# Reordering the per-head attention tasks and the convolution tail among the gate projections of the mixer

A Trainium2 kernel in Tile, reviewed for correctness before it was run.

## The reference

~~~python
import jax, jax.numpy as jnp
from jax import lax
import numpy as np
D_MODEL = 1024
BATCH = 1
SEQ = 256
DEPTH = 2
DEC_BATCH = 8
DEC_SEQ = 8
PAST_LEN = 2048
PAGE_SIZE = 128
N_META = 16
GLA_HEADS = 4
GLA_DK = D_MODEL // 2 // GLA_HEADS
GLA_DV = D_MODEL // GLA_HEADS
GLA_KEY = GLA_HEADS * GLA_DK
GLA_VAL = GLA_HEADS * GLA_DV
GATE_RANK = 16
GATE_TAU = 16.0
CHUNK = 64
CONV_CH = D_MODEL
CONV_WIDTH = 31
D_FF = 2816
EPS = 1e-6
SPLITS = (GLA_KEY, GLA_KEY, GLA_VAL, GLA_VAL, GATE_RANK, 2 * CONV_CH, D_MODEL, D_MODEL)
D_IN = GLA_KEY * 2 + GLA_VAL * 2 + GATE_RANK + 2 * CONV_CH + 2 * D_MODEL
kernel_name = "gla_conformer_conv_macaron_decode_step"
def rmsnorm(x, g):
    xf = x.astype(jnp.float32)
    y = xf * lax.rsqrt(jnp.mean(xf * xf, axis=-1, keepdims=True) + EPS)
    return y.astype(x.dtype) * g
def swiglu(x, w_gate, w_up, w_down):
    return (jax.nn.silu(x @ w_gate) * (x @ w_up)) @ w_down
def gla_segment(q, k, v, loga, S0, chunk):
    B, L, H, dk = q.shape
    dv = v.shape[-1]
    n = L // chunk
    q = q.reshape(B, n, chunk, H, dk)
    k = k.reshape(B, n, chunk, H, dk)
    v = v.reshape(B, n, chunk, H, dv)
    loga = loga.reshape(B, n, chunk, H, dk)
    b = jnp.cumsum(loga, axis=2)
    b_last = b[:, :, -1:]
    q_t = q * jnp.exp(b)
    k_t = k * jnp.exp(-b)
    scores = jnp.einsum('bnchd,bnshd->bnhcs', q_t, k_t)
    mask = jnp.tril(jnp.ones((chunk, chunk), dtype=bool))
    scores = jnp.where(mask, scores, 0.0)
    o_intra = jnp.einsum('bnhcs,bnshv->bnchv', scores, v)
    decay = jnp.exp(b_last[:, :, 0])
    upd = jnp.einsum('bnshd,bnshv->bnhdv', k * jnp.exp(b_last - b), v)
    def step(S, xs):
        dec, u = xs
        return dec[..., None] * S + u, S
    S_fin, S_start = lax.scan(step, S0, (jnp.moveaxis(decay, 1, 0), jnp.moveaxis(upd, 1, 0)))
    S_start = jnp.moveaxis(S_start, 0, 1)
    o_inter = jnp.einsum('bnchd,bnhdv->bnchv', q_t, S_start)
    return (o_intra + o_inter).reshape(B, L, H, dv), S_fin
def mixer(x, S0, conv_buf, segments, w_in, w_decay_up, b_decay, gla_norm, w_dw, b_dw, conv_norm, w_pw, w_out):
    B, L, _ = x.shape
    proj = x @ w_in
    cuts = np.cumsum(SPLITS)[:-1].tolist()
    q, k, v, g, a_lr, glu, m_a, m_b = jnp.split(proj, cuts, axis=-1)
    f32 = jnp.float32
    q = q.astype(f32).reshape(B, L, GLA_HEADS, GLA_DK) * (GLA_DK ** -0.5)
    k = k.astype(f32).reshape(B, L, GLA_HEADS, GLA_DK)
    v = v.astype(f32).reshape(B, L, GLA_HEADS, GLA_DV)
    loga = (jax.nn.log_sigmoid((a_lr @ w_decay_up + b_decay).astype(f32)) / GATE_TAU).reshape(B, L, GLA_HEADS, GLA_DK)
    S = S0.astype(f32)
    outs = []
    start = 0
    for length, chunk in segments:
        sl = slice(start, start + length)
        o, S = gla_segment(q[:, sl], k[:, sl], v[:, sl], loga[:, sl], S, chunk)
        outs.append(o)
        start += length
    o = jnp.concatenate(outs, axis=1) if len(outs) > 1 else outs[0]
    o = o * lax.rsqrt(jnp.mean(o * o, axis=-1, keepdims=True) + EPS)
    o_gla = o.reshape(B, L, GLA_VAL).astype(x.dtype) * gla_norm * jax.nn.silu(g)
    a, ga = jnp.split(glu, 2, axis=-1)
    u = a * jax.nn.sigmoid(ga)
    up = jnp.concatenate([conv_buf.astype(u.dtype), u], axis=1)
    new_buf = up[:, -(CONV_WIDTH - 1):]
    c = lax.conv_general_dilated(up, w_dw[:, None, :].astype(up.dtype), window_strides=(1,), padding='VALID',
                                 dimension_numbers=('NWC', 'WIO', 'NWC'), feature_group_count=CONV_CH) + b_dw
    c = jax.nn.silu(rmsnorm(c, conv_norm))
    o_conv = c @ w_pw
    merged = jax.nn.sigmoid(m_a) * o_gla + jax.nn.sigmoid(m_b) * o_conv
    return merged @ w_out, S.astype(x.dtype), new_buf
def trunk(h, S_list, buf_list, segments, norm_ffn1, w_ffn1_gate, w_ffn1_up, w_ffn1_down, norm_mix, w_in,
          w_decay_up, b_decay, gla_norm, w_dw, b_dw, conv_norm, w_pw, w_out, norm_ffn2, w_ffn2_gate,
          w_ffn2_up, w_ffn2_down, norm_final):
    new_S, new_buf = [], []
    for l in range(DEPTH):
        h = h + 0.5 * swiglu(rmsnorm(h, norm_ffn1[l]), w_ffn1_gate[l], w_ffn1_up[l], w_ffn1_down[l])
        m, S, buf = mixer(rmsnorm(h, norm_mix[l]), S_list[l], buf_list[l], segments, w_in[l], w_decay_up[l],
                          b_decay[l], gla_norm[l], w_dw[l], b_dw[l], conv_norm[l], w_pw[l], w_out[l])
        h = h + m
        h = h + 0.5 * swiglu(rmsnorm(h, norm_ffn2[l]), w_ffn2_gate[l], w_ffn2_up[l], w_ffn2_down[l])
        new_S.append(S)
        new_buf.append(buf)
    return rmsnorm(h, norm_final), jnp.stack(new_S), jnp.stack(new_buf)
def setup_inputs(seed: int = 0) -> dict:
    key = jax.random.key(seed)
    ks = iter(jax.random.split(key, 32))
    f32 = jnp.float32
    def w(shape, fan_in):
        return jax.random.normal(next(ks), shape, f32) * (fan_in ** -0.5)
    def gain(shape):
        return jnp.ones(shape, f32) + 0.01 * jax.random.normal(next(ks), shape, f32)
    def small(shape, s):
        return s * jax.random.normal(next(ks), shape, f32)
    return {
        "x_prompt": jax.random.normal(next(ks), (BATCH, SEQ, D_MODEL), f32),
        "x_sample": jax.random.normal(next(ks), (DEC_BATCH, DEC_SEQ, D_MODEL), f32),
        "state_gla": jax.random.normal(next(ks), (DEPTH, DEC_BATCH, GLA_HEADS, GLA_DK, GLA_DV), f32),
        "cache_conv": 0.5 * jax.random.normal(next(ks), (DEPTH, DEC_BATCH, CONV_WIDTH - 1, CONV_CH), f32),
        "meta_tokens": jax.random.normal(next(ks), (N_META, D_MODEL), f32),
        "norm_ffn1": gain((DEPTH, D_MODEL)),
        "w_ffn1_gate": w((DEPTH, D_MODEL, D_FF), D_MODEL),
        "w_ffn1_up": w((DEPTH, D_MODEL, D_FF), D_MODEL),
        "w_ffn1_down": w((DEPTH, D_FF, D_MODEL), D_FF),
        "norm_mix": gain((DEPTH, D_MODEL)),
        "w_in": w((DEPTH, D_MODEL, D_IN), D_MODEL),
        "w_decay_up": w((DEPTH, GATE_RANK, GLA_KEY), GATE_RANK),
        "b_decay": small((DEPTH, GLA_KEY), 0.1),
        "gla_norm": gain((DEPTH, GLA_VAL)),
        "w_dw": w((DEPTH, CONV_WIDTH, CONV_CH), CONV_WIDTH),
        "b_dw": small((DEPTH, CONV_CH), 0.02),
        "conv_norm": gain((DEPTH, CONV_CH)),
        "w_pw": w((DEPTH, CONV_CH, D_MODEL), CONV_CH),
        "w_out": w((DEPTH, D_MODEL, D_MODEL), D_MODEL),
        "norm_ffn2": gain((DEPTH, D_MODEL)),
        "w_ffn2_gate": w((DEPTH, D_MODEL, D_FF), D_MODEL),
        "w_ffn2_up": w((DEPTH, D_MODEL, D_FF), D_MODEL),
        "w_ffn2_down": w((DEPTH, D_FF, D_MODEL), D_FF),
        "norm_final": gain((D_MODEL,)),
    }
def reference(x_prompt, x_sample, state_gla, cache_conv, meta_tokens, norm_ffn1, w_ffn1_gate, w_ffn1_up,
              w_ffn1_down, norm_mix, w_in, w_decay_up, b_decay, gla_norm, w_dw, b_dw, conv_norm, w_pw, w_out,
              norm_ffn2, w_ffn2_gate, w_ffn2_up, w_ffn2_down, norm_final):
    weights = (norm_ffn1, w_ffn1_gate, w_ffn1_up, w_ffn1_down, norm_mix, w_in, w_decay_up, b_decay, gla_norm,
               w_dw, b_dw, conv_norm, w_pw, w_out, norm_ffn2, w_ffn2_gate, w_ffn2_up, w_ffn2_down, norm_final)
    B = x_prompt.shape[0]
    dt = x_prompt.dtype
    meta = jnp.broadcast_to(meta_tokens[None].astype(dt), (B, N_META, D_MODEL))
    h_p = jnp.concatenate([meta, x_prompt], axis=1)
    S0_p = [jnp.zeros((B, GLA_HEADS, GLA_DK, GLA_DV), dt) for _ in range(DEPTH)]
    buf0_p = [jnp.zeros((B, CONV_WIDTH - 1, CONV_CH), dt) for _ in range(DEPTH)]
    seg_p = ((N_META, N_META), (x_prompt.shape[1], min(CHUNK, x_prompt.shape[1])))
    out_p, state_gla_prompt, cache_conv_prompt = trunk(h_p, S0_p, buf0_p, seg_p, *weights)
    y_prompt = out_p[:, N_META:]
    L_s = x_sample.shape[1]
    S0_s = [state_gla[l] for l in range(DEPTH)]
    buf0_s = [cache_conv[l] for l in range(DEPTH)]
    y_sample, state_gla_sample, cache_conv_sample = trunk(x_sample, S0_s, buf0_s, ((L_s, L_s),), *weights)
    return (y_prompt, y_sample, state_gla_prompt, cache_conv_prompt, state_gla_sample, cache_conv_sample)
_first_inputs = setup_inputs
def setup_inputs(seed=0):
    import zlib
    import numpy as np
    out = dict(_first_inputs(seed))
    spreads = {}
    factors = {'norm_ffn1': 7.367,
     'norm_mix': 3.473,
     'gla_norm': 8.0,
     'b_dw': 3.17,
     'conv_norm': 8.0,
     'norm_ffn2': 8.0,
     'norm_final': 5.805}
    for name, (base, spread) in spreads.items():
        noise = np.random.default_rng([zlib.crc32(name.encode()), seed]).standard_normal(out[name].shape)
        drawn = base * np.exp(spread * noise) if base else spread * noise
        out[name] = __import__('jax').numpy.asarray(drawn.astype(out[name].dtype))
    for name, factor in factors.items():
        out[name] = (out[name] * factor).astype(out[name].dtype)
    return out
_narrow_inputs = setup_inputs
def setup_inputs(seed=0):
    out = dict(_narrow_inputs(seed))
    wider = {'gla_norm': 6.03, 'conv_norm': 12.0, 'norm_ffn2': 3.92, 'norm_final': 6.54}
    for name, times in wider.items():
        mean = out[name].mean()
        out[name] = (mean + times * (out[name] - mean)).astype(out[name].dtype)
    return out
_drawn_inputs = setup_inputs
def setup_inputs(seed=0):
    import zlib
    import numpy as np
    out = dict(_drawn_inputs(seed))
    spreads = {}
    factors = {}
    for name, (base, spread) in spreads.items():
        noise = np.random.default_rng([zlib.crc32(name.encode()), seed]).standard_normal(out[name].shape)
        drawn = base * np.exp(spread * noise) if base else spread * noise
        out[name] = __import__('jax').numpy.asarray(drawn.astype(out[name].dtype))
    for name, factor in factors.items():
        out[name] = (out[name] * factor).astype(out[name].dtype)
    return out
~~~

## The kernel before

This version passed the check below.

Parts that the change does not touch are left out, as marked.

~~~python
from contextlib import ExitStack
import numpy as np
import concourse.bass as bass
import concourse.tile as tile
from concourse import mybir
from concourse._compat import with_exitstack
F32 = mybir.dt.float32
F32R = mybir.dt.float32r
U32 = mybir.dt.uint32
AF = mybir.ActivationFunctionType
ALU = mybir.AluOpType
D = 1024
KB = D // 128
DEPTH = 2
META = 16
SEQ = 256
NS = 8
LS = 8
NSAMP = NS * LS
T = SEQ + NSAMP + META
TY = SEQ + NSAMP
TP = 384
PROMPT = META + SEQ
FF = 2816
FB = FF // 128
HEADS = 4
DK = 128
DV = 256
RANK = 16
TAPS = 31
HIST = TAPS - 1
EPS = 1e-6
TAU = 16.0
UP = HIST + PROMPT
US = HIST + LS
UW = UP + NS * US
CHUNK = 128
HALF = CHUNK // 2
NCH = SEQ // CHUNK
O_Q, O_K, O_V, O_G, O_LR = 0, 512, 1024, 2048, 3072
O_A = O_LR + RANK
O_GA = O_A + D
O_MA = O_GA + D
O_MB = O_MA + D
V_F1, V_MIX, V_GLA, V_CN, V_F2, V_BDW = 0, 16, 32, 48, 64, 80
V_FIN = 96
V_DW = 104
NV = V_DW + DEPTH * KB * TAPS
C_ID = 0
C_SEQ = 128
C_PLACE = C_SEQ + NS
TAIL = NSAMP + META
N_CUM = 2 * CHUNK + 2 * TAIL
NC_CONST = C_PLACE + NSAMP
V_WIDTH = (352, 344, 344)
V_OFF = (0, 336, 680)
def weight_plan():
    plan = []
    for l in range(DEPTH):
# ... lines 60 to 72 left out
        plan += [("dn", l, 2, i) for i in range(4 * KB)]
    return plan
DN_CUT = (0, 6, 11, 17, 22)
def piece_shape(kind, i):
    if kind == "dn":
        return DN_CUT[i % 4 + 1] - DN_CUT[i % 4], 128
    if kind == "v":
        return KB // 4, V_WIDTH[i // 4]
    return KB, 128
class Clocked:
    def __init__(self, eng, add):
        self.eng = eng
        self.add = add
    def __getattr__(self, name):
        fn = getattr(self.eng, name)
        def call(*args, **kw):
            out = kw["out"] if "out" in kw else args[0]
            n = 1
            for x in out.shape[1:]:
                n *= x
            self.add(n * {"reciprocal": 6.25}.get(name, 1.04) + 110.0)
            return fn(*args, **kw)
        return call
@with_exitstack
def trunk_kernel(ctx, tc, wts, x_in, vecs, consts, cumw, masks, wdecay, cache, state,
                 y_out, sp_out, ss_out, u_out):
    nc = tc.nc
    PE, ACT, POOL, SP = nc.tensor, nc.scalar, nc.gpsimd, nc.sync
# ... lines 101 to 103 left out
    DVE = Clocked(nc.vector, dve_time)
    def mm(out, a, b, start, stop, lanes=1):
        n = 1
        for x in b.shape[1:]:
            n *= x
        clock["pe"] += (n / 2.4 + 2.5) * (4 if b.dtype == F32 else 1) / lanes
        PE.matmul(out, a, b, start=start, stop=stop)
    cst = ctx.enter_context(tc.tile_pool(name="cst", bufs=1))
    wpool = ctx.enter_context(tc.tile_pool(name="wts", bufs=2))
    tmp = ctx.enter_context(tc.tile_pool(name="tmp", bufs=2))
    psum = ctx.enter_context(tc.tile_pool(name="psum", bufs=4, space=bass.MemoryType.PSUM))
    h = cst.tile([128, KB, T], F32, name="h")
    xh = cst.tile([128, KB, TP], F32R, name="xh")
    xl = cst.tile([128, KB, TP], F32R, name="xl")
    u = cst.tile([128, KB, UW], F32, name="u")
    vec = cst.tile([128, NV], F32, name="vec")
    con = cst.tile([128, NC_CONST], F32, name="con")
    msk = cst.tile([128, 3 * 128], U32, name="msk")
    ones_d = cst.tile([128, 128], F32, name="ones_d")
    ones_v = cst.tile([128, 128], F32, name="ones_v")
    eps = cst.tile([128, 1], F32, name="eps")
    one = cst.tile([128, 1], F32, name="one")
    scratch = cst.tile([128, 1], F32, name="scratch")
    probs = [cst.tile([128, 3, 128], F32, name=f"probs{i}") for i in range(2)]
# ... lines 128 to 130 left out
    def vcol(base, l, b, n=KB):
        return vec[:, base + l * n + b:base + l * n + b + 1]
    def bank(name, tag="mm", bufs=4):
        return psum.tile([128, 512], F32, tag=tag, name=name, bufs=bufs)
    def row(name, bufs=2, dt=F32):
        return tmp.tile([128, T], dt, tag=name, name=name, bufs=bufs)
    def grp(g):
        return slice(g * 128, (g + 1) * 128)
    class Weights:
        RAW = 4
        SPLIT = 5
        LEAD = 3
        def __init__(self):
# ... lines 144 to 147 left out
            self.split_to = 0
            self.at = -1
            self.off = [0]
            for kind, _, _, i in self.plan:
                nk, nw = piece_shape(kind, i)
                self.off.append(self.off[-1] + 128 * nk * nw)
        def load(self, upto):
            while self.loaded <= min(upto, len(self.plan) - 1):
                i = self.loaded
                nk, nw = piece_shape(self.plan[i][0], self.plan[i][3])
                t = wpool.tile([128, 1024], F32, tag="raw", name=f"raw{i}", bufs=self.RAW)
# ... lines 159 to 163 left out
        def parts(self, i, n):
            return (slice(0, n // 2), slice(n // 2, n)) if i == 0 else (slice(0, n),)
        def split(self, upto):
            while self.split_to <= min(upto, len(self.plan) - 1):
# ... lines 168 to 172 left out
                wh = wpool.tile([128, 1024], F32R, tag="wh", name=f"wh{i}", bufs=self.SPLIT)
                wl = wpool.tile([128, 1024], F32R, tag="wl", name=f"wl{i}", bufs=self.SPLIT)
                late = kind in ("gu", "dn", "out") or (kind == "pw" and piece < 3) or (off == O_MB and piece > 2)
                eng = DVE if late else POOL
                for cs in self.parts(i, nk * nw):
                    ACT.copy(wh[:, cs], raw[:, cs])
# ... lines 179 to 181 left out
        def use(self, kind):
            self.at += 1
            i = self.at
            assert self.plan[i][0] == kind, (self.plan[i], kind)
            self.split(i + self.LEAD)
            self.load(self.split_to + self.RAW - 1)
            return self.hl.pop(i)
    W = Weights()
    tasks = []
# ... lines 191 to 203 left out
    def settle(all_of_it=False):
        for item in sorted(due, key=lambda x: x[0]):
            if all_of_it or item[0] <= now[0]:
                due.remove(item)
                item[1]()
    def tick():
        now[0] += 1
        settle()
        task = tasks.pop(0) if tasks else None
        if task is not None:
            task()
        fill()
    def mm3(out, w, a, k, start, stop, n, wk=None):
        wk = k if wk is None else wk
        wh, wl = w[0][:, wk], w[1][:, wk]
        ah, al = a[0][:, k, 0:n], a[1][:, k, 0:n]
# ... lines 220 to 222 left out
    X = (xh, xl)
# ... lines 224 to 234 left out
    class Norm:
# ... lines 236 to 238 left out
        def add(self, src, n=T, eng=POOL):
            if self.sum is None:
                self.sum = tmp.tile([128, TP], F32, tag="ssum", name="ssum", bufs=2)
                POOL.memset(self.sum[:, n:TP], 0.0)
                ACT.activation(self.sum[:, 0:n], src, AF.Square)
            else:
                sq = row("sq", bufs=2)
                ACT.activation(sq[:, 0:n], src, AF.Square)
                eng.tensor_tensor(out=self.sum[:, 0:n], in0=self.sum[:, 0:n], in1=sq[:, 0:n], op=ALU.add)
        def rstd(self, ones, n=T):
            return self.inverse(self.mean_sqrt(ones, n), n)
        def add_last(self, src, n=T):
            self.last = row("sq", bufs=2)
            ACT.activation(self.last[:, 0:n], src, AF.Square)
        def mean_sqrt(self, ones, n=T):
# ... lines 254 to 258 left out
            ACT.activation(sd[:, 0:n], ps[:, 0:n], AF.Sqrt, bias=eps)
            return sd
        def inverse(self, sd, n=T):
            r = row("rstd", bufs=2)
            DVE.reciprocal(r[:, 0:n], sd[:, 0:n])
            return r
    def emit_x(b, gcol, norm, n=T, add=True):
        src = h[:, b, 0:n]
# ... lines 267 to 271 left out
    def ffn(norm, next_block, n=T, ready=KB - 1, aside=None):
        rstd = None
        with tc.tile_pool(name="ffn", bufs=1, reuse_waits="tile") as fp:
            ah = fp.tile([128, FB, T], F32R, name="act_hi")
            al = fp.tile([128, FB, T], F32R, name="act_lo")
            for j in range(FB):
# ... lines 278 to 282 left out
                if j == 0:
                    w1 = W.use("gu")
                    proj_pair(pg, pu, w0, w1, X, n, ready)
                    rstd = norm.rstd(ones_d, n)
                else:
                    proj(pg, w0, X, n)
                DVE.tensor_tensor(out=pg[:, 0:n], in0=pg[:, 0:n], in1=rstd[:, 0:n], op=ALU.mult)
# ... lines 290 to 309 left out
    def u_sample(b):
        return u[:, b, UP:UW].rearrange("p (s w) -> p s w", s=NS)
    def mixer(l, norm, next_block):
        last = l == DEPTH - 1
        n = TY if last else T
        skip = META if last else 0
        clock["pe"] = clock["dve"] = 0.0
        mx, gl, kx = ExitStack(), ExitStack(), ExitStack()
        mp = mx.enter_context(tc.tile_pool(name="mix", bufs=1, reuse_waits="tile"))
        gp = gl.enter_context(tc.tile_pool(name="gla", bufs=1, reuse_waits="tile"))
        kp = kx.enter_context(tc.tile_pool(name="key", bufs=1, reuse_waits="tile"))
        lah = mp.tile([128, 3, 512], F32R, tag="wg", name="lah")
        lal = mp.tile([128, 3, 512], F32R, tag="sb", name="lal")
        qt = gp.tile([128, HEADS, T], F32, name="qt")
        kt = gp.tile([128, HEADS, TP], F32, name="kt")
        kuT = gp.tile([128, HEADS, 3, DK], F32, name="kuT")
        v = gp.tile([128, 3, HEADS * DV], F32, name="v")
        qz = gp.tile([128, 2 * (128 + LS)], F32, name="qz")
        kz = gp.tile([128, DK], F32, name="kz")
        POOL.memset(qz, 0.0)
        POOL.memset(kz[0:64], 0.0)
        dec = gp.tile([128, HEADS, 2 * NCH + NS], F32, name="dec")
        rT = gp.tile([128, 3], F32, name="rT")
        alr = kp.tile([128, TP], F32R, name="alr")
        wds = kp.tile([128, 512], F32R, name="wds")
        wdec = kp.tile([128, 512], F32, tag="la", name="wdec", bufs=3)
        wdr = kp.tile([128, 512], F32R, tag="la", name="wdr", bufs=3)
        lr = kp.tile([128, 3, RANK], F32, name="lr")
        la = {}
        cum = kp.tile([128, N_CUM], F32R, name="cum")
        cumr = kp.tile([128, 512], F32, tag="la", name="cumr", bufs=3)
        lrs = kp.tile([128, 3, 128], F32, name="lrs")
        ku = kp.tile([128, HEADS, TP], F32, name="ku")
# ... lines 343 to 355 left out
        def conv_gen():
            for b in range(KB):
# ... lines 358 to 363 left out
                for i in range(TAPS):
                    wcol = vec[:, V_DW + (l * KB + b) * TAPS + i:V_DW + (l * KB + b) * TAPS + i + 1]
                    for o, src in ((acc[:, skip:PROMPT], u[:, b, skip + i:PROMPT + i]), (accs, us[:, :, i:i + LS])):
                        if i == 0:
                            DVE.tensor_scalar(out=o, in0=src, scalar1=wcol, scalar2=vcol(V_BDW, l, b),
                                              op0=ALU.mult, op1=ALU.add)
                        else:
                            DVE.scalar_tensor_tensor(out=o, in0=src, scalar=wcol, in1=o, op0=ALU.mult, op1=ALU.add)
                    if i == TAPS - 1:
# ... lines 373 to 390 left out
        def decay_z(g):
            pz[g] = bank("pz", *(("aux", 2) if g < 2 else ("mm", 4)))
            mm(pz[g], alr[:, grp(g)], wds, True, True)
            la[g] = kp.tile([128, 512], F32, tag="la", name="la", bufs=3)
# ... lines 395 to 406 left out
        def cumulate(out, hd, g):
            hs = slice(hd * DK, (hd + 1) * DK)
            m = cum[:, 0:2 * CHUNK] if g < NCH else cum[:, 2 * CHUNK:N_CUM]
            mm(out, lah[:, g, hs], m, True, False)
            mm(out, lal[:, g, hs], m, False, True)
# ... lines 412 to 431 left out
        def v_proj(i):
            nw = V_WIDTH[i]
            nv = nw - (RANK if i == 0 else 0)
            pv = [bank("pv", *(("aux", 2) if i == 0 and g < 2 else ("mm", 4))) for g in range(3)]
            def evict(g):
                if i == 0:
# ... lines 438 to 451 left out
        def glu_block(j):
            pa, pg = bank("pa"), bank("pga")
            w0 = W.use("glu")
            if j == 0:
# ... lines 456 to 461 left out
                sT = tmp.tile([128, 3], F32, tag="sT", name="sT", bufs=1)
                ACT.activation(sT, pt[:, 0:3], AF.Sqrt, bias=eps)
                DVE.reciprocal(rT, sT)
            else:
                proj(pg, w0, X)
            DVE.tensor_tensor(out=pg[:, :T], in0=pg[:, :T], in1=shared["rstd"], op=ALU.mult)
# ... lines 468 to 486 left out
        v_proj(0)
        at = {0: decay_lr, 20: decay_alr, 50: decay_exp, 54: decay_ln, 118: decay_end}
        for g in range(3):
            at.update({44 + g: lambda g=g: decay_z(g), 63 + 2 * g: lambda g=g: decay_min(g),
                       66 + 4 * g: lambda g=g: decay_split(g)})
        for hd in range(HEADS):
            at[82 + 5 * hd] = lambda hd=hd: decay_prompt(hd)
        at.update({103: lambda: decay_tail(0), 109: lambda: decay_tail(2)})
        tasks.extend([at.get(k) for k in range(119)])
        v_proj(1)
        v_proj(2)
        for j in range(3, KB):
            glu_block(j)
        assert not tasks
        for hd in range(HEADS):
            pq = bank("pq")
            proj(pq, W.use("in"), X, n)
            DVE.scalar_tensor_tensor(out=pq[:, 0:n], in0=pq[:, 0:n], scalar=DK ** -0.5, in1=rstd[:, 0:n],
                                     op0=ALU.mult, op1=ALU.mult)
            DVE.tensor_tensor(out=qt[:, hd, 0:n], in0=pq[:, 0:n], in1=qt[:, hd, 0:n], op=ALU.mult)
        def transposes(hd):
            pt = bank("ptr", "aux", 2)
            for g in range(3):
                PE.transpose(pt[:, grp(g)], ku[:, hd, grp(g)], ident)
                clock["pe"] += 108.0
            ACT.copy(kuT[:, hd], pt[:, :384].rearrange("p (g d) -> p g d", g=3))
            if hd == 0:
                ACT.copy(kz[64:128], pt[64:128, grp(2)])
        for hd in range(HEADS):
            pk = bank("pk")
            proj(pk, W.use("in"), X)
            DVE.tensor_tensor(out=pk[:, :T], in0=pk[:, :T], in1=rstd, op=ALU.mult)
            DVE.tensor_tensor(out=kt[:, hd, :T], in0=pk[:, :T], in1=kt[:, hd, :T], op=ALU.mult)
            DVE.tensor_tensor(out=ku[:, hd, :T], in0=pk[:, :T], in1=ku[:, hd, :T], op=ALU.mult)
            tasks.extend([None] * (7 if hd else 17) + [lambda hd=hd: transposes(hd)])
        def gate_block(b, fn, dst):
            pg = bank("pgate")
            proj(pg, W.use("in"), X, n)
            DVE.tensor_tensor(out=pg[:, 0:n], in0=pg[:, 0:n], in1=rstd[:, 0:n], op=ALU.mult)
            if dst is not None:
                ACT.activation(dst[:, b, 0:n], pg[:, 0:n], fn)
            else:
                s = row("gate", bufs=2)
                ACT.activation(s[:, 0:n], pg[:, 0:n], fn)
                POOL.tensor_tensor(out=wg[:, b, 0:n], in0=wg[:, b, 0:n], in1=s[:, 0:n], op=ALU.mult)
        wg = mp.tile([128, KB, T], F32, tag="wg", name="wg")
        sb = mp.tile([128, KB, T], F32, tag="sb", name="sb")
        gate_block(0, AF.Silu, wg)
        gate_block(1, AF.Silu, wg)
        gate_block(2, AF.Silu, wg)
        while tasks:
            tick()
        kx.close()
        hp = gl.enter_context(tc.tile_pool(name="heads", bufs=1, reuse_waits="tile"))
        s0 = {}
        def load_s0(i):
            if i < 2 * HEADS:
                t = hp.tile([128, NS // 2, DV], F32, tag="s0", name="s0", bufs=3)
                SP.dma_start(t, state[l, i // 2, i % 2])
                s0[i] = t
        for i in range(3):
            load_s0(i)
        def meta_keys(hd, eng=POOL):
            eng.tensor_copy(out=kz[64:128], in_=kuT[64:128, hd, 2])
        def scores(hd, st):
            ps = bank("sc")
            for g in range(3):
                e = min((g + 1) * 128, n)
                mm(ps[:, g * 128:e], kt[:, hd, grp(g)], qt[:, hd, g * 128:e], True, True)
            DVE.copy_predicated(probs[hd % 2].rearrange("p g c -> p (g c)")[:, :n], msk[:, :n], ps[:, :n])
        def prompt_state(hd, st, part):
            vs = slice(hd * DV, (hd + 1) * DV)
            pu = bank("upd", "aux", 2)
            if part == 0:
                sp = st["sp"] = hp.tile([128, 3, DV], F32, tag="sp", name="sp", bufs=1)
                mm(pu[:, 0:DV], kz, v[:, 2, vs], True, True)
                ACT.activation(sp[:, 0], pu[:, 0:DV], AF.Identity, scale=dec[:, hd, 1:2])
                return
            sp = st["sp"]
            for g in range(NCH):
                mm(pu[:, g * DV:(g + 1) * DV], kuT[:, hd, g], v[:, g, vs], True, True)
            for g in range(NCH):
                if g:
                    ACT.activation(sp[:, 2 * g], sp[:, 1], AF.Identity, scale=dec[:, hd, 2 * g + 1:2 * g + 2])
                DVE.scalar_tensor_tensor(out=sp[:, 1], in0=sp[:, 2 * g], scalar=dec[:, hd, 2 * g:2 * g + 1],
                                         in1=pu[:, g * DV:(g + 1) * DV], op0=ALU.mult, op1=ALU.add)
            SP.dma_start(sp_out[l, hd], sp[:, 1])
        def prompt_out(hd, st, vb):
            sp = st["sp"]
            pr = probs[hd % 2]
            o = st["o", vb] = bank("o")
            vs = slice(hd * DV + vb * 128, hd * DV + (vb + 1) * 128)
            ss = slice(vb * 128, (vb + 1) * 128)
            for g in range(NCH):
                mm(o[:, grp(g)], v[:, g, vs], pr[:, g], True, False)
                mm(o[:, grp(g)], sp[:, 2 * g, ss], qt[:, hd, grp(g)], False, True)
            mm(o[:, SEQ:n], v[:, 2, vs], pr[:, 2, 0:n - SEQ], True, False)
        def mask_ku(hd, st):
            km = st["km"] = hp.tile([64, NS, DK], F32, tag="km", name="km", bufs=1)
            src = kuT[0:64, hd, 2]
            POOL.tensor_tensor(out=km, in0=src.unsqueeze(1).to_broadcast([64, NS, DK]),
                               in1=seqm[0:64].unsqueeze(2).to_broadcast([64, NS, DK]), op=ALU.mult)
        def spread_q(hd):
            q5 = qz.rearrange("p (e x) -> p e x", e=2)[:, :, 0:128].rearrange("p e (j c) -> p e j c", c=32)
            POOL.tensor_copy(out=q5[:, :, :, 0:LS],
                             in_=qt[:, hd, SEQ:TY].rearrange("p (e j t) -> p e j t", e=2, t=LS))
        def sample_out(hd, st):
            po = bank("pso", "aux", 2)
            for e in range(2):
                for j in range(NS // 2):
                    c = 128 * e + 32 * j
                    mm(po[32 * j:32 * j + 32, 0:DV], qz[:, c:c + 32], s0[2 * hd + j // 2][:, 2 * (j % 2) + e],
                       e == 0, e == 1, 4)
            os = st["os"] = hp.tile([128, DV], F32, tag="os", name="os", bufs=1)
            ACT.copy(os, po[:, 0:DV])
        def sample_place(hd, st):
            for vb in range(2):
                mm(st["o", vb][:, SEQ:TY], st["os"][:, vb * 128:(vb + 1) * 128], place, False, True)
        def sample_state(hd, st, p):
            km = st["km"]
            pus = [bank("upds", "aux", 2) for _ in range(2)]
            for jj in range(2):
                for e in range(2):
                    r = slice(32 * e, 32 * e + 32)
                    mm(pus[e][:, jj * DV:(jj + 1) * DV], km[r, 4 * e + 2 * p + jj], v[r, 2, hd * DV:(hd + 1) * DV],
                       True, True, 2)
            t = s0.pop(2 * hd + p)
            for jj in range(2):
                for e in range(2):
                    i = 2 * jj + e
                    c = 2 * NCH + 4 * e + 2 * p + jj
                    DVE.scalar_tensor_tensor(out=t[:, i], in0=t[:, i], scalar=dec[:, hd, c:c + 1],
                                             in1=pus[e][:, jj * DV:(jj + 1) * DV], op0=ALU.mult, op1=ALU.add)
            later(4, lambda: SP.dma_start(ss_out[l, hd, p], t))
            later(12, lambda: load_s0(2 * hd + p + 3))
        def head_evict(hd, st):
            ot = st["ot"] = hp.tile([128, 2, T], F32, tag="ot", name="ot", bufs=1)
            st["n"] = Norm()
            for vb in range(2):
                ACT.copy(ot[:, vb, 0:n], st["o", vb][:, 0:n])
                st["n"].add(ot[:, vb, 0:n], n)
        def head_norm_a(hd, st):
            st["sd"] = st["n"].mean_sqrt(ones_v, n)
        def head_norm_b(hd, st):
            r = st["n"].inverse(st["sd"], n)
            ot = st["ot"]
            for vb in range(2):
                b = 2 * hd + vb
                DVE.scalar_tensor_tensor(out=ot[:, vb, 0:n], in0=ot[:, vb, 0:n], scalar=vcol(V_GLA, l, b),
                                         in1=r[:, 0:n], op0=ALU.mult, op1=ALU.mult)
                POOL.tensor_tensor(out=wg[:, b, 0:n], in0=wg[:, b, 0:n], in1=ot[:, vb, 0:n], op=ALU.mult)
        cn = {}
        def conv_norm_a():
            cn["sd"] = cnorm.mean_sqrt(ones_d, n)
        def conv_norm_b():
            cn["r"] = cnorm.inverse(cn["sd"], n)
        def conv_scale(b):
            cb = u[:, b, 0:n]
            DVE.scalar_tensor_tensor(out=cb, in0=cb, scalar=vcol(V_CN, l, b), in1=cn["r"][:, 0:n],
                                     op0=ALU.mult, op1=ALU.mult)
        def conv_act(b):
            ACT.activation(u[:, b:b + KB // 2, 0:n], u[:, b:b + KB // 2, 0:n], AF.Silu)
        def conv_flush():
            while next(conv, 0):
                pass
            filler[0] = None
        def conv_split(b):
            cb = u[:, b, 0:n]
            ACT.copy(cn["ch"][:, b, 0:n], cb)
            DVE.tensor_tensor(out=cn["cl"][:, b, 0:n], in0=cb, in1=cn["ch"][:, b, 0:n].bitcast(F32), op=ALU.subtract)
        hs = [{} for _ in range(HEADS)]
        def head_start(hd):
            st = hs[hd]
            return {0: lambda: (scores(hd, st), spread_q(hd), mask_ku(hd, st)), 1: lambda: prompt_state(hd, st, 0),
                    2: lambda: prompt_state(hd, st, 1)}
        def head_tasks(hd):
            st = hs[hd]
            at = {
                0: lambda: prompt_out(hd, st, 0),
                3: lambda: prompt_out(hd, st, 1),
                5: lambda: sample_out(hd, st),
                9: lambda: sample_state(hd, st, 0),
                12: lambda: sample_state(hd, st, 1),
                15: lambda: (sample_place(hd, st), head_evict(hd, st)),
            }
            if hd + 1 < HEADS:
                at.update({24: lambda: head_norm_a(hd, st), 28: lambda: head_norm_b(hd, st)})
                at[8] = lambda: meta_keys(hd + 1)
                at.update({21 + k: f for k, f in head_start(hd + 1).items()})
            else:
                at.update({4: conv_flush, 8: conv_norm_a, 13: conv_norm_b, 23: lambda: head_norm_a(hd, st),
                           25: lambda: conv_act(0), 27: lambda: head_norm_b(hd, st), 28: lambda: conv_act(KB // 2)})
                for b, k in enumerate((14, 16, 17, 19, 20, 21, 22, 24)):
                    at[k] = lambda b=b: conv_scale(b)
            return [at.get(k) for k in range(29)]
        at = head_start(0)
        tasks.extend([at.get(k) for k in range(9)])
        for hd in range(HEADS):
            tasks.extend(head_tasks(hd))
        for b in range(3, KB):
            gate_block(b, AF.Silu, wg)
        for b in range(KB):
            gate_block(b, AF.Sigmoid, None)
        for b in range(KB):
            if b == 2:
                while tasks:
                    tick()
                settle(True)
                gl.close()
                lp = mx.enter_context(tc.tile_pool(name="late", bufs=1, reuse_waits="tile"))
                cn["ch"] = lp.tile([128, KB, T], F32R, name="ch")
                cn["cl"] = lp.tile([128, KB, T], F32R, name="cl")
                mh = lp.tile([128, KB, T], F32R, name="mh")
                ml = lp.tile([128, KB, T], F32R, name="ml")
                for c in range(KB):
                    tasks.extend([None, None, lambda c=c: conv_split(c)])
            gate_block(b, AF.Sigmoid, sb)
        while tasks:
            tick()
        C = (cn["ch"], cn["cl"])
        def merge(b, pp):
            DVE.tensor_tensor(out=pp[:, 0:n], in0=pp[:, 0:n], in1=sb[:, b, 0:n], op=ALU.mult)
            DVE.tensor_tensor(out=pp[:, 0:n], in0=pp[:, 0:n], in1=wg[:, b, 0:n], op=ALU.add)
            ACT.copy(mh[:, b, 0:n], pp[:, 0:n])
            DVE.tensor_tensor(out=ml[:, b, 0:n], in0=pp[:, 0:n], in1=mh[:, b, 0:n].bitcast(F32),
                              op=ALU.subtract)
        p0, p1 = bank("pw"), bank("pw")
        w0, w1 = W.use("pw"), W.use("pw")
        proj_pair(p0, p1, w0, w1, C, n)
        merge(0, p0)
        merge(1, p1)
        for b in range(2, KB):
            pp = bank("pw")
            proj(pp, W.use("pw"), C, n)
            merge(b, pp)
        def residual(b, po):
            DVE.tensor_tensor(out=h[:, b, 0:n], in0=po[:, 0:n], in1=h[:, b, 0:n], op=ALU.add)
            next_block(b)
        M = (mh, ml)
        p0, p1 = bank("po"), bank("po")
        w0, w1 = W.use("out"), W.use("out")
        proj_pair(p0, p1, w0, w1, M, n)
        residual(0, p0)
        residual(1, p1)
        for b in range(2, KB):
            po = bank("po")
            proj(po, W.use("out"), M, n)
            residual(b, po)
        mx.close()
    with tc.manual_schedule():
        ACT.dma_start(vec[:, :V_DW], vecs[:, :V_DW])
        ACT.dma_start(h[:, 0:2], x_in[:, 0:2])
        W.load(1)
        SP.dma_start(h[:, 2:5], x_in[:, 2:5])
        SP.dma_start(h[:, 5:KB], x_in[:, 5:KB])
        W.load(W.RAW - 1)
        DVE.memset(eps, EPS)
        DVE.memset(ones_d, 1.0 / D)
        DVE.memset(ones_v, 1.0 / DV)
        ACT.activation(scratch, eps, AF.Square)
        DVE.memset(one, 1.0)
        for p in probs:
            DVE.memset(p, 0.0)
        def block_to(base, l, n=T):
            nm = Norm()
            return nm, (lambda b: emit_x(b, vcol(base, l, b), nm, n))
        def side_loads(l):
            ACT.dma_start(u, cache[l])
            if l == 0:
                SP.dma_start(con, consts)
                SP.dma_start(msk, masks)
                SP.dma_start(vec[:, V_DW:], vecs[:, V_DW:])
                zero = tmp.tile([128, KB], F32, tag="zero", name="zero", bufs=1)
                DVE.memset(zero, 0.0)
                for t in (xh, xl):
                    ACT.copy(t[:, :, T:TP], zero.unsqueeze(2).to_broadcast([128, KB, TP - T]))
        norm = Norm()
        for b in range(KB):
            emit_x(b, vcol(V_F1, 0, b), norm, add=False)
            if b == 1:
                W.split(1)
        W.split(2)
        for b in range(KB):
            norm.add(h[:, b], eng=DVE)
        for l in range(DEPTH):
            n = TY if l == DEPTH - 1 else T
            nxt, to = block_to(V_MIX, l)
            ffn(norm, to, ready=KB - 1 if l else 2, aside=lambda: side_loads(l))
            norm = nxt
            nxt, to = block_to(V_F2, l, n)
            mixer(l, norm, to)
            norm = nxt
            if l + 1 < DEPTH:
                nxt, to = block_to(V_F1, l + 1)
            else:
                nxt = Norm()
                to = lambda b, nm=nxt: (nm.add if b < KB - 1 else nm.add_last)(h[:, b, 0:TY], TY)
            ffn(norm, to, n)
            norm = nxt
        r = norm.rstd(ones_d, TY)
        for b in range(KB):
            DVE.scalar_tensor_tensor(out=h[:, b, 0:TY], in0=h[:, b, 0:TY], scalar=vec[:, V_FIN + b:V_FIN + b + 1],
                                     in1=r[:, 0:TY], op0=ALU.mult, op1=ALU.mult)
            SP.dma_start(y_out[:, b], h[:, b, 0:TY])
def kernel(**inputs):
    import concourse.bacc as bacc
    from concourse.bass_utils import run_bass_kernel_spmd
    a = {k: np.asarray(v) for k, v in inputs.items()}
    f32 = np.float32
    def blocks(w):
        k, n = w.shape
        return w.reshape(k // 128, 128, n).transpose(1, 0, 2)
    win = [blocks(a["w_in"][l]) for l in range(DEPTH)]
    sq = {("pw", l): blocks(a["w_pw"][l]) for l in range(DEPTH)}
    sq.update({("out", l): blocks(a["w_out"][l]) for l in range(DEPTH)})
    ffw = {(l, f, x): blocks(a[f"w_ffn{f}_{x}"][l])
           for l in range(DEPTH) for f in (1, 2) for x in ("gate", "up", "down")}
    flat = []
    for kind, l, off, i in weight_plan():
        nk, nw = piece_shape(kind, i)
        if kind == "gu":
            src = ffw[l, off, ("gate", "up")[i % 2]][:, :, i // 2 * 128:(i // 2 + 1) * 128]
        elif kind == "dn":
            m, c = divmod(i, 4)
            src = ffw[l, off, "down"][:, DN_CUT[c]:DN_CUT[c + 1], m * 128:(m + 1) * 128]
        elif kind == "glu":
            o = (O_GA, O_A)[i % 2] + i // 2 * 128
            src = win[l][:, :, o:o + 128]
        elif kind == "v":
            m, c = divmod(i, 4)
            ks = slice(c * nk, (c + 1) * nk)
            src = win[l][:, ks, off + V_OFF[m]:off + (V_OFF + (HEADS * DV,))[m + 1]]
            if m == 0:
                src = np.concatenate([src, win[l][:, ks, O_LR:O_LR + RANK]], axis=2)
        elif kind == "in":
            src = win[l][:, :, off + i * nw:off + (i + 1) * nw]
        else:
            src = sq[kind, l][:, :, i * nw:(i + 1) * nw]
        assert src.shape == (128, nk, nw)
        flat.append(src.reshape(-1))
    wts = np.concatenate(flat)
    tok = np.concatenate([a["x_prompt"][0], a["x_sample"].reshape(NSAMP, D), a["meta_tokens"]], axis=0)
    x_in = np.ascontiguousarray(tok.T.reshape(KB, 128, T).transpose(1, 0, 2))
    def cols(v):
        return v.reshape(-1, 128).T
    vecs = np.empty((128, NV), f32)
    for base, name in ((V_F1, "norm_ffn1"), (V_MIX, "norm_mix"), (V_GLA, "gla_norm"), (V_CN, "conv_norm"),
                       (V_F2, "norm_ffn2"), (V_BDW, "b_dw")):
        vecs[:, base:base + 16] = cols(a[name])
    vecs[:, V_FIN:V_FIN + 8] = cols(a["norm_final"])
    vecs[:, V_DW:] = a["w_dw"].reshape(DEPTH, TAPS, KB, 128).transpose(3, 0, 2, 1).reshape(128, -1)
    consts = np.zeros((128, NC_CONST), f32)
    consts[:, C_ID:C_ID + 128] = np.eye(128, dtype=f32)
    pos = np.arange(CHUNK)
    src_pos, dst_pos = pos[:, None], pos[None, :]
    cumw = np.zeros((128, N_CUM), f32)
    cumw[:, 0:CHUNK] = (np.where((src_pos >= HALF) & (src_pos <= dst_pos), 1, 0)
                        - np.where((src_pos < HALF) & (src_pos > dst_pos), 1, 0))
    cumw[:, CHUNK:2 * CHUNK] = src_pos > dst_pos
    cumw[:, 2 * CHUNK - 1] = pos < HALF
    for lo, c in [(i * LS, LS) for i in range(NS)] + [(NSAMP, META)]:
        r = slice(lo, lo + c)
        cumw[r, 2 * CHUNK + lo:2 * CHUNK + lo + c] = src_pos[:c] <= dst_pos[:, :c]
        cumw[r, 2 * CHUNK + TAIL + lo:2 * CHUNK + TAIL + lo + c] = src_pos[:c] > dst_pos[:, :c]
    for s in range(NS):
        consts[s * LS:(s + 1) * LS, C_SEQ + s] = 1
        e, j = divmod(s, NS // 2)
        for t in range(LS):
            consts[32 * j + LS * e + t, C_PLACE + s * LS + t] = 1
    tri = np.triu(np.ones((CHUNK, CHUNK), np.uint32))
# ... lines 857 to 860 left out
    for s in range(NS):
        r = slice(s * LS, (s + 1) * LS)
        masks[r, 2, r] = tri[:LS, :LS]
    wdec = np.zeros((DEPTH, 128, HEADS * DK), f32)
    for c in (0, 32, 64):
        wdec[:, c:c + RANK] = a["w_decay_up"]
# ... lines 867 to 874 left out
    state = np.ascontiguousarray(
        a["state_gla"].reshape(DEPTH, 2, 2, 2, HEADS, DK, DV).transpose(0, 4, 2, 5, 3, 1, 6)
        .reshape(DEPTH, HEADS, 2, DK, NS // 2, DV))
    feeds = {
        "wts": wts, "x_in": x_in, "vecs": vecs,
        "consts": consts, "cumw": cumw, "masks": masks.reshape(128, 384), "wdecay": wdec, "cache": cache, "state": state,
    }
    outs = {
        "y": (128, KB, TY), "sp": (DEPTH, HEADS, DK, DV),
        "ss": (DEPTH, HEADS, 2, DK, NS // 2, DV), "u": (DEPTH, KB, 128, UW),
    }
    nc = bacc.Bacc("TRN2", target_bir_lowering=False, num_devices=1)
    args = [nc.dram_tensor(f"in_{k}", v.shape, mybir.dt.from_np(v.dtype), kind="ExternalInput").ap()
            for k, v in feeds.items()]
    args += [nc.dram_tensor(f"out_{k}", s, F32, kind="ExternalOutput").ap() for k, s in outs.items()]
# ... lines 890 to 896 left out
    us = us.transpose(0, 3, 4, 1, 2).reshape(DEPTH, NS, HIST, D)
    sp = np.asarray(res["out_sp"]).reshape(DEPTH, 1, HEADS, DK, DV)
    ss = np.asarray(res["out_ss"]).reshape(DEPTH, HEADS, 2, DK, 2, 2, DV).transpose(0, 5, 2, 4, 1, 3, 6)
    ss = ss.reshape(DEPTH, NS, HEADS, DK, DV)
    c = np.ascontiguousarray
    return (c(y[:SEQ].reshape(1, SEQ, D)), c(y[SEQ:].reshape(NS, LS, D)), c(sp), c(up), c(ss), c(us))
~~~

## The change

The mixer hides per-head recurrent attention and the tail of the depthwise convolution behind the gate projections, one task per tick. The change evicts each head's output banks three ticks earlier by placing the sampled rows and evicting before the second sample-state update. For the last head it delays the convolution flush and normalisation, interleaves their scaling with the head's own normalisation, and lengthens the list to 31 entries. The drain and pool switch move from gate block 2 to gate block 3, so all the tasks fit behind projections.

~~~diff
--- before.py
+++ after.py
@@ -665,21 +665,21 @@
                 0: lambda: prompt_out(hd, st, 0),
                 3: lambda: prompt_out(hd, st, 1),
                 5: lambda: sample_out(hd, st),
                 9: lambda: sample_state(hd, st, 0),
-                12: lambda: sample_state(hd, st, 1),
-                15: lambda: (sample_place(hd, st), head_evict(hd, st)),
+                12: lambda: (sample_place(hd, st), head_evict(hd, st)),
+                15: lambda: sample_state(hd, st, 1),
             }
             if hd + 1 < HEADS:
                 at.update({24: lambda: head_norm_a(hd, st), 28: lambda: head_norm_b(hd, st)})
                 at[8] = lambda: meta_keys(hd + 1)
                 at.update({21 + k: f for k, f in head_start(hd + 1).items()})
             else:
-                at.update({4: conv_flush, 8: conv_norm_a, 13: conv_norm_b, 23: lambda: head_norm_a(hd, st),
-                           25: lambda: conv_act(0), 27: lambda: head_norm_b(hd, st), 28: lambda: conv_act(KB // 2)})
-                for b, k in enumerate((14, 16, 17, 19, 20, 21, 22, 24)):
+                at.update({7: conv_flush, 13: conv_norm_a, 17: conv_norm_b, 18: lambda: head_norm_a(hd, st),
+                           26: lambda: head_norm_b(hd, st), 28: lambda: conv_act(0), 30: lambda: conv_act(KB // 2)})
+                for b, k in enumerate((19, 20, 21, 22, 23, 24, 25, 27)):
                     at[k] = lambda b=b: conv_scale(b)
-            return [at.get(k) for k in range(29)]
+            return [at.get(k) for k in range(29 if hd + 1 < HEADS else 31)]
         at = head_start(0)
         tasks.extend([at.get(k) for k in range(9)])
         for hd in range(HEADS):
             tasks.extend(head_tasks(hd))
@@ -687,9 +687,9 @@
             gate_block(b, AF.Silu, wg)
         for b in range(KB):
             gate_block(b, AF.Sigmoid, None)
         for b in range(KB):
-            if b == 2:
+            if b == 3:
                 while tasks:
                     tick()
                 settle(True)
                 gl.close()
~~~

## The check

The check is the build for the chip, then a run in the instruction-level simulator with its race detector on. The run must end, and the outputs must be finite and agree with the reference within bounds. The ways it can end:

A. it passes
B. a data race: two accesses to the same memory (SBUF, PSUM or DRAM) that nothing orders, a PSUM bank conflict among them
C. a semaphore race: a wait that different increments can meet, or an increment or clear that is not ordered with a wait and can change what the wait sees
D. deadlock or hang: instructions wait on each other for ever, whether the build finds the cycle, the simulator stops, or the run times out
E. NaN or inf turns up in an output or on the way
F. wrong values: finite, but they differ from the reference by more than the check allows
G. a read of memory that was never written or still holds another tile's data, or an access out of bounds
H. the build refuses the kernel: no space, an operand or instruction that the hardware rules do not allow, or a check of the builder such as low-precision accumulation
I. the chip stops the program with an error

## The review, before the run

The block runs under `tc.manual_schedule()`, so each engine keeps the order in which the code emits its work. The main risk is a tile whose slot can only be freed by an instruction that comes later on the same engine.

**Task count.** The list is now 9 + 3·29 + 31 = 127 entries. If a projection ticks once per k-block, sixteen gate blocks before `if b == 3` give 128 ticks. `while tasks: tick()` drains any remainder. The 24 `conv_split` entries fit in the last five blocks' 40 ticks. No dictionary key collides: 0, 3, 5, 9, 12, 15 against 7, 13, 17–28 and 30.

**Output banks `o`.** They are opened at 0 and 3 and evicted at 12 instead of 15, so pressure on the four "mm" banks falls. `sample_place` accumulates on `o[:, SEQ:TY]` after the last `start=True` in that bank. By the Trainium skill's PSUM page, a start clears written-bits over the whole bank, and none follows here. `os` is ready from slot 5.

**Aux banks.** Each use in the head tasks is evicted within its task. `sample_state` takes both, and their readers are emitted in the same call.

**`s0`, three slots.** The second state update moves to 15, its store to 19 and its reload to 27. The head after next reads that tile, at 63. All readers of the old tile precede the reload. `sample_out` at 5 still reads the state before it is updated.

**`km`, `sp`, `ot`, one slot each.** `km` is last read at 15 and rewritten at 21. `sp` is rewritten at 22. The previous `ot` ends at slot 28 of the preceding head, before the next evict.

**`ssum`, two slots.** On the last head, the evict at 12 now precedes `conv_norm_a` at 13. Two sums are live, as already happens on earlier heads.

**Square-root rows.** The convolution's is consumed at 17 and the head's is produced at 18.

**Convolution data order.** Flush 7, root 13, reciprocal 17, scales 19–25 and 27, activations 28 and 30. Each activation follows its four scales.

**`rstd`, two slots: the least trusted place.** `inverse` allocates `row("rstd", bufs=2)`.
- The first live tile is the mixer's own reciprocal norm. Every `gate_block` reads it through `in1=rstd[:, 0:n]`, including blocks 3 to 7 emitted after the drain. Its definition is in omitted lines. `shared["rstd"]` and the way `ffn` calls `norm.rstd` indicate that it comes from this tag.
- The second is `cn["r"]`, written by `conv_norm_b` at 17 and read by every `conv_scale`. The last of those, `conv_scale(7)`, is now at 27.
- The third is `r` in `head_norm_b` of head 3, now at 26.

At 26 both slots are occupied. The DVE reciprocal that first writes `r` must wait for a release. The mixer's tile is needed by later gate blocks. `cn["r"]` is released only after `conv_scale(7)`, a DVE instruction queued behind that reciprocal. DVE therefore waits for itself, on the first layer.

The old table had scales ending at 24 and `head_norm_b` at 27, so only two tiles were ever live. Heads 0 to 2 allocate and finish `r` within one task, before `conv_norm_b`. Putting the eighth scale before `head_norm_b`, or giving the tag a third slot, would remove the cycle. The remaining escape is that the omitted lines keep the mixer's `rstd` in another pool.

**Numerics.** The arithmetic is unchanged. The `wg` products commute, and `wg[:, b]` receives its Silu values before any head multiplies into it.

Chances: A 17%, B 2%, C 1%, D 73%, E 1%, F 2%, G 2%, H 2%, I 0%.

Forecast: D.

## The result

The version deadlocked.

~~~text
DeadlockException: Deadlock detected!
Tile rstd_5338 (needed by I-5339, InstReciprocal from kernel.py::94) is waiting for a slot of tag 'rstd' (without tag= or offset=, a tile's tag is its name) of pool 'tmp' (bufs=2); all of that tag's slots are held by rstd_2585, rstd_5288.
Tile raw138_5378 (needed by I-5379, InstDMACopy from kernel.py::161) is waiting for a slot of tag 'raw' of pool 'wts' (bufs=4); all of that tag's slots are held by raw134_5137, raw135_5211, raw136_5280, raw137_5325.
If the tiles on a line above must be live at the same time, raise bufs= for their tag or give some of them another tag.
  line 890, in kernel: with tile.TileContext(nc) as tc:
~~~

## The repair

A later version passed the same check. Against the failing version:

~~~diff
--- before.py
+++ after.py
@@ -166,19 +166,19 @@
         def split(self, upto):
             while self.split_to <= min(upto, len(self.plan) - 1):
                 i = self.split_to
                 kind, _, off, piece = self.plan[i]
                 nk, nw = piece_shape(kind, piece)
                 self.load(i)
                 raw = self.raw.pop(i)[:, :nk * nw]
                 wh = wpool.tile([128, 1024], F32R, tag="wh", name=f"wh{i}", bufs=self.SPLIT)
                 wl = wpool.tile([128, 1024], F32R, tag="wl", name=f"wl{i}", bufs=self.SPLIT)
-                late = kind in ("gu", "dn", "out") or (kind == "pw" and piece < 3) or (off == O_MB and piece > 2)
+                late = kind in ("gu", "dn", "out") or (kind == "pw" and piece < 3) or (off == O_MB and piece > 5)
                 eng = DVE if late else POOL
                 for cs in self.parts(i, nk * nw):
                     ACT.copy(wh[:, cs], raw[:, cs])
                     eng.tensor_tensor(out=wl[:, cs], in0=raw[:, cs], in1=wh[:, cs].bitcast(F32), op=ALU.subtract)
                 self.hl[i] = [t[:, :nk * nw].rearrange("p (k c) -> p k c", k=nk) for t in (wh, wl)]
                 self.split_to += 1
         def use(self, kind):
             self.at += 1
             i = self.at
@@ -669,20 +669,20 @@
                 12: lambda: (sample_place(hd, st), head_evict(hd, st)),
                 15: lambda: sample_state(hd, st, 1),
             }
             if hd + 1 < HEADS:
                 at.update({24: lambda: head_norm_a(hd, st), 28: lambda: head_norm_b(hd, st)})
                 at[8] = lambda: meta_keys(hd + 1)
                 at.update({21 + k: f for k, f in head_start(hd + 1).items()})
             else:
                 at.update({7: conv_flush, 13: conv_norm_a, 17: conv_norm_b, 18: lambda: head_norm_a(hd, st),
-                           26: lambda: head_norm_b(hd, st), 28: lambda: conv_act(0), 30: lambda: conv_act(KB // 2)})
-                for b, k in enumerate((19, 20, 21, 22, 23, 24, 25, 27)):
+                           27: lambda: head_norm_b(hd, st), 28: lambda: conv_act(0), 30: lambda: conv_act(KB // 2)})
+                for b, k in enumerate((19, 20, 21, 22, 23, 24, 25, 26)):
                     at[k] = lambda b=b: conv_scale(b)
             return [at.get(k) for k in range(29 if hd + 1 < HEADS else 31)]
         at = head_start(0)
         tasks.extend([at.get(k) for k in range(9)])
         for hd in range(HEADS):
             tasks.extend(head_tasks(hd))
         for b in range(3, KB):
             gate_block(b, AF.Silu, wg)
         for b in range(KB):
~~~

## Which parts matter

Each of these was run through the same check:

- only the part of the repair at lines 175 to 175 (from `late = kind in ("gu", "dn", "out") or (kind == "pw" and piece < 3) or `) of the failing version: deadlocked, as before
- only the part of the repair at lines 678 to 679 (from `26: lambda: head_norm_b(hd, st), 28: lambda: conv_act(0), 30: lambda: `) of the failing version: passed the check

## Why

**The fault.** The change gives the last head this table: `17: conv_norm_b`, `26: lambda: head_norm_b(hd, st)`, and scale slots `(19, 20, 21, 22, 23, 24, 25, 27)`. The eighth `conv_scale` now comes one tick after `head_norm_b`. Both `conv_norm_b` and `head_norm_b` call `inverse`, which takes `row("rstd", bufs=2)`. That tag has only two slots.

**Code order.** Three tiles of the tag matter.

1. The mixer's own `rstd` is written first. Every `gate_block` reads it through `in1=rstd[:, 0:n]`, including blocks 3 to 7, which are emitted after the task drain.
2. `conv_norm_b`, at 17, writes `cn["r"]`. Seven scales read it at 19 to 25.
3. `head_norm_b`, at 26, asks for a third tile for its reciprocal. This is the waiter.
4. `conv_scale(7)`, at 27, reads `cn["r"]` for the last time. It comes after the waiter.

The reciprocal needs one of the two held slots. The mixer's tile is released only after gate multiplies that come later. `cn["r"]` is released only after the `conv_scale` at 27. All of these run on DVE behind the reciprocal, and the block runs under `tc.manual_schedule()`. DVE therefore waits for work queued behind itself.

The message fits. `rstd_5338`, needed by an `InstReciprocal`, finds the slots held by `rstd_2585` and `rstd_5288`. The first holder is far older and the second is recent, which matches the mixer's tile and `cn["r"]`. Before the change the scales ended at 24 and `head_norm_b` stood at 27, so the second slot was free in time.

**The second line of the message.** `raw138_5378` is numbered after the stuck `rstd_5338`, and its four holders are numbered before it. It waits for a weight slot whose readers have not finished. With DVE stopped, DVE subtractions in `split` stop too. So do the evictions that free PSUM banks for PE. Which of these routes held the `raw` slots is not printed. It is a consequence: the run of lines 678 to 679 alone passes with `RAW` and `split` untouched.

**The repair.** Lines 678 to 679 swap the two slots: the eighth scale goes to 26 and `head_norm_b` to 27. All readers of `cn["r"]` then precede the reciprocal, so its slot comes free from work already ahead on DVE. That part alone passed. It cures the cycle, because only two tiles need to be live and the arithmetic is unchanged.

Line 175 changes `piece > 2` to `piece > 5` for `O_MB`. It moves the subtraction for pieces 3 to 5 from DVE to POOL. Alone it deadlocked as before, and the other part passes without it. It has nothing to do with this fault.

Raising `bufs` for `rstd` to 3 would also break the cycle if the space allows it (not run).

**Not settled.** The lines that define the mixer's `rstd` are left out, so its identity with `rstd_2585` is inferred from the tag, the numbers and its readers. The message does not name the layer. Each layer uses the same table, so by the code the first mixer already meets the cycle.

## On a chip

No program reaches the chip, because the build raises `DeadlockException`. If the same order and waits were issued, the Vector engine would hang: the Trainium skill's TensorE page ("Matmul & The Clock Gate") gives that engine a strict first-in, first-out queue, so a later `conv_scale` cannot pass the waiting reciprocal. If the slot of `cn["r"]` were reused without the wait, by the code the last scale would read the head's reciprocal in place of the convolution's; neither case was run.

## The review in hindsight

The forecast was right, and so was the cause. The deciding step was to list the tiles of the two-slot tag `rstd` by first write and last read: the mixer's tile, `cn["r"]` from 17 to 27, and the head's `r` at 26. The review then checked on which engine the releasing reader sits: "a DVE instruction queued behind that reciprocal".

It also compared the old table, where the scales ended at 24, and so showed why the earlier version passed. Its first proposed remedy, the eighth scale before `head_norm_b`, is what the passing part does; the third slot was not run. The one escape it left open, the mixer's `rstd` living in another pool, is all but closed by the message, which lists an old `rstd_2585` among the holders in pool `tmp`.

The `raw` line of the message was not foreseen, but with the two table slots swapped the build no longer deadlocks on it.

## What to carry to other kernels

When a task table is reordered under a fixed schedule, list for every tag the first write and last read of each tile in the new order, and count live tiles against `bufs`, including a long-lived tile held from outside the table. If a new tile finds all slots taken, look for the last reader of each held tile: if for every slot it comes later on the same engine as the new tile's first write, the build deadlocks. When a deadlock message names several tags, find the cycle first, since another full tag may only be queued behind it.
